# A change to a kernel

A Trainium2 kernel in raw Bass. Each change is traced through the code before it is run; then its result is given, and at the end why.

## The inputs

From the reference program:

~~~python
D_MODEL = 1024
BATCH = 1
SEQ = 1024
DEPTH = 1
DEC_BATCH = 1
DEC_SEQ = 64
PAST_LEN = 1024
CHUNK = 64
Q_BLOCK = 128
H_A = 8
DH_A = 64
H_B = 4
DH_B = 64
DV_B = 2 * DH_B
W_A = H_A * DH_A
W_B = H_B * DV_B
D_FF = 2816
CONV_W = 3
EPS = 1e-6
LAYER_IDX = 1
LAMBDA_INIT = 0.8 - 0.6 * math.exp(-0.3 * (LAYER_IDX - 1))
ALIBI_SLOPES = np.array([2.0 ** (-8.0 * (i + 1) / H_B) for i in range(H_B)], dtype=np.float32)
SPLIT_POINTS = [W_A, 2 * W_A, 3 * W_A, 3 * W_A + H_A,
                3 * W_A + H_A + W_B, 3 * W_A + H_A + 2 * W_B, 3 * W_A + H_A + 3 * W_B,
                3 * W_A + H_A + 3 * W_B + D_MODEL]
N_IN = 3 * W_A + H_A + 3 * W_B + 2 * D_MODEL
kernel_name = 'hybrid_fox_diff_convffn_stream_step'
_drawn_inputs = setup_inputs
def setup_inputs(seed: int = 0) -> dict:
    key = jax.random.key(seed)
    keys = jax.random.split(key, 28)
    def n(i, shape, scale):
        return scale * jax.random.normal(keys[i], shape, jnp.float32)
    return {
        'x_prompt': n(0, (BATCH, SEQ, D_MODEL), 1.0),
        'x_sample': n(1, (DEC_BATCH, DEC_SEQ, D_MODEL), 1.0),
        'cache_a_k': n(2, (DEC_BATCH, PAST_LEN, H_A, DH_A), 1.0),
        'cache_a_v': n(3, (DEC_BATCH, PAST_LEN, H_A, DH_A), 1.0),
        'cache_a_logf': jax.nn.log_sigmoid(2.0 + n(4, (DEC_BATCH, PAST_LEN, H_A), 1.0)),
        'cache_b_k': n(5, (DEC_BATCH, PAST_LEN, H_B, 2, DH_B), 1.0),
        'cache_b_v': n(6, (DEC_BATCH, PAST_LEN, H_B, DV_B), 1.0),
        'state_ffn_conv': n(7, (DEC_BATCH, CONV_W - 1, 2 * D_FF), 1.0),
        'g_attn': 1.0 + n(8, (D_MODEL,), 0.1),
        'w_in': n(9, (D_MODEL, N_IN), D_MODEL ** -0.5),
        'b_f': 2.0 + n(10, (H_A,), 0.5),
        'qn_a': 1.0 + n(11, (DH_A,), 0.1),
        'kn_a': 1.0 + n(12, (DH_A,), 0.1),
        'qn_b': 1.0 + n(13, (DH_B,), 0.1),
        'kn_b': 1.0 + n(14, (DH_B,), 0.1),
        'lambda_q1': n(15, (DH_B,), 0.1),
        'lambda_k1': n(16, (DH_B,), 0.1),
        'lambda_q2': n(17, (DH_B,), 0.1),
        'lambda_k2': n(18, (DH_B,), 0.1),
        'subln_b': 1.0 + n(19, (DV_B,), 0.1),
        'w_oa': n(20, (W_A, D_MODEL), W_A ** -0.5),
        'w_ob': n(21, (W_B, D_MODEL), W_B ** -0.5),
        'w_out': n(22, (D_MODEL, D_MODEL), D_MODEL ** -0.5),
        'g_ffn': 1.0 + n(23, (D_MODEL,), 0.1),
        'w_up': n(24, (D_MODEL, 2 * D_FF), D_MODEL ** -0.5),
        'conv_w': n(25, (CONV_W, 2 * D_FF), CONV_W ** -0.5),
        'conv_b': n(26, (2 * D_FF,), 0.01),
        'w_down': n(27, (D_FF, D_MODEL), D_FF ** -0.5),
    }
def setup_inputs(seed=0):
    import zlib
    import numpy as np
    out = dict(_drawn_inputs(seed))
    spreads = {}
    factors = {'cache_a_logf': 4.407, 'qn_a': 3.28, 'lambda_k2': 4.028, 'conv_b': 8.0}
    for name, (base, spread) in spreads.items():
        noise = np.random.default_rng([zlib.crc32(name.encode()), seed]).standard_normal(out[name].shape)
        drawn = base * np.exp(spread * noise) if base else spread * noise
        out[name] = __import__('jax').numpy.asarray(drawn.astype(out[name].dtype))
    for name, factor in factors.items():
        out[name] = (out[name] * factor).astype(out[name].dtype)
    return out
~~~

## The kernel

This version passes the check below. Parts that the changes do not touch are left out, as marked.

~~~python
import math
from contextlib import ExitStack
import numpy as np
import concourse.bass as bass
from concourse import mybir
F32 = mybir.dt.float32
F32R = mybir.dt.float32r
I32 = mybir.dt.int32
ALU = mybir.AluOpType
ACT = mybir.ActivationFunctionType
AX = mybir.AxisListType.X
P = 128
D = 1024
T_P = 1024
T_S = 64
T = T_P + T_S
PAST = 1024
KB = D // P
DH = 64
H_A = 8
# ... lines 21 to 26 left out
BIG = 2.0 ** 100
# ... lines 28 to 30 left out
Z_QB = 3 * W_A + H_A
Z_KB, Z_VB = Z_QB + W_B, Z_QB + 2 * W_B
Z_G = Z_QB + 3 * W_B
UNITS = 8
TILES = [7, 8, 6, 5, 4, 3, 2, 1, 0]
# ... lines 36 to 58 stand in the diff
             **{a: [("L", b)] for a, b in WEIGHTS_AFTER[nxt].items()}}
    pending = []
    plan = [("GS",)]
    def jobs(names):
        for n in names:
            if n == "SPLIT":
                plan.append((n,))
            elif n[0] == "/":
                plan.append(("HALF", n[1:]))
            else:
                plan.append(("J", n))
                plan.extend(then.get(n, []))
                pending.extend(later.get(n, []))
    def flush():
        plan.extend(pending)
        pending.clear()
    plan.append(("S", 7, 0))
# ... lines 76 to 82 stand in the diff
    for n, i in enumerate(TILES):
        after = TILES[n + 1] if n + 1 < NT else None
        g = gaps[i]
        plan.append(("T", i, 0))
        if after is not None:
            plan.append(("S", after, 0))
# ... lines 89 to 94 stand in the diff
            plan.append(("S", after, 1))
        jobs(g[1])
        if kind == "A":
            plan.append(("AV", i, 1))
            flush()
        elif after is not None:
            plan.append(("C", after))
    plan.append(("OFIN",))
    flush()
    jobs(end)
    assert not pending
    return plan
WEIGHTS_AFTER = {True: {"Q0": "K", "K0": "V", "V2": "G0", "G00": "G1"}, False: {"G00": "G1"}}
BLOCKS = {True: ["Q", "K", "V", "G0", "G1"], False: ["G0", "G1"]}
SLOT = {"FIRST": 0, "Q": 0, "K": 1, "V": 0, "G0": 0, "G1": 1}
def plan_index(plan):
    job, s, grp = {}, {}, {}
# ... lines 112 to 121 left out
def build(nc, ins, outs):
# ... lines 123 to 126 left out
    (y_p, y_s, p_ak, p_av, p_alogf, p_bk, p_bv, p_conv, s_ak, s_av, s_alogf, s_bk, s_bv, s_conv) = outs
    w_in_v = w_in.rearrange("(k p) n -> p k n", p=P)
    col = lambda a, t: a.rearrange("o (t p) (u h) d -> u (o p) t (h d)", t=t, h=2)
    def heads(a, tiles):
        if len(a.shape) == 5:
            return a.rearrange("o (t p) u m d -> u (o p) t (m d)", t=tiles)
        if a.shape[3] == P:
            return a.rearrange("o (t p) u d -> u (o p) t d", t=tiles)
        return a.rearrange("o (t p) (u h) d -> u (o p) t (h d)", t=tiles, h=2)
# ... lines 136 to 138 left out
    c_scr = nc.dram_tensor("c_scr", (2, H_A, T), F32).ap()
# ... lines 140 to 143 left out
    ident = sb("ident", [P, P])
# ... lines 145 to 166 left out
    banks = [pb(f"bank{i}", [P, 512]) for i in range(2)]
# ... lines 168 to 172 left out
    ring_d = [banks[0], banks[1], psO]
    three = [psS[:, 512 * c:512 * c + CHUNKS[c][1]] for c in range(3)]
    sb_n, _ = alloc(xact)
    xn = [sb_n("xn_hi", [P, KB, T], F32R), sb_n("xn_lo", [P, KB, T], F32R)]
    wraw = sb_n("wraw", [P, KB, P])
# ... lines 178 to 184 stand in the diff
    x_tm = sb1("x_tm", [P, NT, D])
    xT = sb1("xT", [P, KB, T])
    sq1 = [sb1(f"sq1_{i}", [P, T]) for i in range(2)]
# ... lines 188 to 194 stand in the diff
    clog_tm = sb1("clog_tm", [P, 8, H_A])
    clog = sb1("clog", [H_A, PAST])
    s1.close()
    s1b = ExitStack()
    sb1b, _ = alloc(s1b)
# ... lines 200 to 207 left out
    sb2, _ = alloc(s2)
    qs = [sb2(f"q_{'hl'[h]}", [P, T], F32R) for h in range(2)]
    ks = [sb2(f"k_{'hl'[h]}", [P, T], F32R) for h in range(2)]
    v_hl = sb2("v_hl", [P, NT, 2, P], F32R)
    kcs = [sb2(f"kc_{'hl'[h]}", [P, PAST], F32R) for h in range(2)]
    vc_hl = sb2("vc_hl", [P, 8, 2, P], F32R)
    zq, zk, zv = (sb2(n, [P, T]) for n in ("zq", "zk", "zv"))
# ... lines 215 to 226 stand in the diff
    s2.close()
    xact.close()
    s3 = ExitStack()
    sb3, _ = alloc(s3)
    wraw3 = [sb3(f"wraw3_{s}", [P, KB, P]) for s in range(2)]
# ... lines 232 to 278 left out
    S = {n: sem(n) for n in names}
    def wait(e, name, value):
        if isinstance(value, int) and value <= 0:
            return
        e.wait_ge(S[name], value)
    def hold(e, name, value, own):
        if isinstance(value, int) and value <= 0:
            return
        e.wait_ge(S[name], value)
        e.sem_inc(S[own], 1)
# ... lines 289 to 293 left out
    J1 = {n: i + 1 for i, n in enumerate(JOBS1)}
# ... lines 295 to 315 left out
    def _(sp):
        sp.dma_start(x_tm[:, 0:8, :], x_p.rearrange("o (t p) d -> (o p) t d", p=P)).then_inc(S["ld_x"], 16)
        sp.dma_start(x_tm[0:T_S, 8, :], x_s[0]).then_inc(S["ld_xs"], 16)
        def load_w(dst, b, src):
            wait(sp, "wl_d", b - 1)
            sp.dma_start(dst, src).then_inc(S["wraw_s"], 16)
        for n, c in enumerate([Z_F, Z_QA, Z_KA, Z_VA]):
            load_w(wraw[:], n + 1, w_in_v[:, :, c:c + P])
        def cols(base, first, u):
# ... lines 325 to 327 left out
            lo = base - first * P
# ... lines 329 to 340 left out
        wait(sp, "pj_f", J_PRO + 7 * J_UNIT + INDEX["B", False][0]["G12"])
# ... lines 342 to 356 left out
        base, f0 = 8, 0
        up = w_up.rearrange("(k p) (h j c) -> j h p k c", p=P, c=P, h=2)
        dn = w_down.rearrange("(k p) (i s c) -> i s p k c", p=P, c=P, s=2)
        for ng in GROUPS:
            with sp.Fori(0, ng) as i:
                for s in range(2):
                    sp.wait_ge(S["w3l"], i * 2 + (2 * base + s - 1))
                    sp.dma_start(wraw3[s][:], up[i + f0][s]).then_inc(S[f"w3_s{s}"], 16)
            base += ng
            with sp.Fori(0, 4) as i:
                for s in range(2):
                    sp.wait_ge(S["w3l"], i * 2 + (2 * base + s - 1))
                    sp.dma_start(wraw3[s][:, 0:ng, :], dn[i][s][:, f0:f0 + ng, :]).then_inc(S[f"w3_s{s}"], 16)
            base += 4
            f0 += ng
    @block.gpsimd
    def _(pool):
        pool.memset(ident[:], 0.0).then_inc(S["idt"], 1)
        pool.wait_ge(S["idt"], 1)
        pool.affine_select(out=ident[:], in_=ident[:], compare_op=ALU.not_equal, fill=1.0, base=0,
# ... lines 377 to 383 stand in the diff
        pool.memset(half_ones[DH:P, DH:P], 1.0 / DH).then_inc(S["cst"], 1)
        pool.wait_ge(S["cst"], 5)
        pool.memset(maskf[:], 0.0).then_inc(S["msk"], 1)
        pool.wait_ge(S["msk"], 1)
        pool.affine_select(out=maskf[:], in_=maskf[:], compare_op=ALU.is_ge, fill=BIG, base=0,
                           pattern=[[-1, P]], channel_multiplier=1).then_inc(S["msk"], 1)
# ... lines 390 to 394 left out
        for i, g in enumerate((qn_a, kn_a, qn_b, kn_b)):
            for h in range(2):
                pool.dma_start(small[DH * h:DH * h + DH, 1 + i:2 + i],
                               g.rearrange("(p a) -> p a", a=1)).then_inc(S["ld_small"], 16)
        pool.dma_start(sub_g, subln.rearrange("(p a) -> p a", a=1)).then_inc(S["ld_small"], 16)
        pool.dma_start(bf_t, b_f.rearrange("(p a) -> p a", a=1)).then_inc(S["ld_small"], 16)
        for i, l in enumerate((l_q1, l_k1, l_q2, l_k2)):
            pool.dma_start(lamv[:, i, :], l.rearrange("(a d) -> a d", a=1).broadcast_to([P, DH])).then_inc(S["ld_small"], 16)
        pool.dma_start(clog_tm[:], c_alogf.rearrange("o (t p) h -> (o p) t h", p=P)).then_inc(S["ld_clog"], 16)
# ... lines 404 to 409 stand in the diff
        pool.dma_start(c_scr[0, :, 0:T_P], csum[:, 0, 0:T_P]).then_inc(S["c_out"], 16)
        pool.dma_start(c_scr[1], csum[:, 1, :]).then_inc(S["c_out"], 16)
        pool.wait_ge(S["lfT_e"], 1)
        pool.dma_start(p_alogf.rearrange("o (t p) h -> (o p) t h", p=P), lf_tm[:, 0:8, :]).then_inc(S["lf_out"], 16)
        pool.dma_start(s_alogf[0], lf_tm[0:T_S, 8, :]).then_inc(S["lf_out"], 16)
# ... lines 415 to 450 stand in the diff
            for g in range(2):
# ... lines 452 to 457 stand in the diff
        units(pool, body)
        pool.wait_ge(S["pj_f"], J_PRO + 7 * J_UNIT + INDEX["B", False][0]["G12"])
        pool.wait_ge(S["st_o"], 16 * 7)
        pool.dma_start(o_all[:, 0:7, :], o_scr[0:7].rearrange("u p t -> p u t")).then_inc(S["ld_o0"], 16)
        pool.wait_ge(S["pj_d"], J_PRO + 7 * J_UNIT + INDEX["B", False][0]["OT2"])
# ... lines 463 to 486 left out
        with pool.Fori(0, 4) as i:
            for s in range(2):
                hold(pool, "yT_free", i * 6 + (3 * s + 6), "hold_pool")
                pool.dma_start(yp[i][s], y_tm[s][:, 0:8, :]).then_inc(S[f"y_o{s}"], 16)
                pool.dma_start(ys[i][s], y_tm[s][0:T_S, 8, :]).then_inc(S[f"y_o{s}"], 16)
        for name, value in (("lf_out", 32), ("st_v", 32 * 8), ("st_k", 32 * 8), ("edge_o", 32),
                            ("y_o0", 128), ("y_o1", 128)):
            pool.wait_ge(S[name], value)
    @block.tensor
    def _(pe):
        def mm(out, w, x, first, last, **kw):
            return pe.matmul(out, w, x, start=first, stop=last, **kw)
        def split_product(out, ws, xs, kblocks, tok, lo=0, hi=None):
# ... lines 500 to 534 left out
        for t in range(8):
            r = pe.transpose(psT[0:H_A, P * t:P * t + P], clog_tm[:, t, :], ident[:])
        r.then_inc(S["clT_f"], 1)
        def proj(bank, block_no, slot, c, lo, hi):
            if c == 0 and lo == 0:
                pe.wait_ge(S["wl_d"], block_no)
            c0, m = CHUNKS[c]
            return split_product(bank[:, 0:m], wsp[slot], xn, range(KB), slice(c0, c0 + m), lo, hi)
        def transposed(bank, src, tiles, tail_rows=T_S):
            for j, t in enumerate(tiles):
                n = T_S if t == 8 else P
                r = pe.transpose(bank[0:n, P * j:P * j + P], src[:, P * t:P * t + n], ident[:])
            return r
        def job(name, n, idx, base_of, U=None, lo=0, hi=None):
            bank = banks[(idx - 1) % 2]
            if lo == 0:
                wait(pe, "pj_d", n - 2)
                if U is not None and U.nxt:
                    for x in range(2):
                        if idx - 2 == U.job[f"KC{x}"]:
                            pe.wait_ge(S["kcl_d"], U.u * 2 + (3 + x))
            kind, c = name[:-1], int(name[-1])
            if kind in ("F", "Q", "K", "V", "G0", "G1"):
                if U is None:
                    no, slot = PROLOGUE_BLOCKS[kind]
                else:
                    no, slot = U.block(kind), SLOT[kind]
                    if idx <= 2 and lo == 0:
                        pe.wait_ge(S["kcl_d"], U.u * 2 + 2)
                r = proj(bank, no, slot, c, lo, hi)
                if hi is not None:
                    return
            elif kind == "SS":
                pe.wait_ge(S["pj_d"], base_of("QK"[c] + "2"))
                if U is None and c == 0:
                    pe.wait_ge(S["cst"], 5)
                for t in range(NT):
                    m = T_S if t == 8 else P
                    r = mm(bank[0:m, 2 * t:2 * t + 2], (sqq, sqk)[c][:, P * t:P * t + m], half_ones[:, 0:P:DH], True, True)
            elif kind in ("NQ", "NK"):
                if name == "NQ0":
                    pe.wait_ge(S["rt_d"], 1 if U is None else U.u + 2)
                pe.sem_inc(S["hold_pe"], 1)
                for j, t in enumerate(TGROUPS[c]):
                    m = T_S if t == 8 else P
                    for h in range(2):
                        src = root[0:m, t, "QK".index(kind[1]), h:h + 1].broadcast_to([m, DH])
                        r = mm(bank[DH * h:DH * h + DH, P * j:P * j + m], src, ident[0:m, 0:m], True, True)
            elif kind == "VT":
                pe.wait_ge(S["pj_d"], base_of("V2"))
                r = transposed(bank, zv, TGROUPS[c])
            elif kind == "KT":
                pe.wait_ge(S["norm_d"], 1 if U is None else U.u + 2)
                r = transposed(bank, zk, TGROUPS[c])
# ... lines 589 to 595 stand in the diff
                else:
                    pe.wait_ge(S["of_d"], U.u - 3)
                for j, t in enumerate(TGROUPS[c]):
                    r = pe.transpose(bank[:, P * j:P * j + P], o_tm[:, t, :], ident[:])
            r.then_inc(S["pj_f"], 1)
        for it in PROLOGUE_PLAN:
            if isinstance(it, str):
                if it == "F0":
                    pe.wait_ge(S["wl_d"], 1)
                    for k in range(KB):
                        pe.wait_ge(S["xl_s"], k + 1)
                        for c in range(2):
                            r = proj(banks[c], 1, PROLOGUE_BLOCKS["F"][1], c, 3 * k, 3 * k + 3)
                            if k == KB - 1:
                                r.then_inc(S["pj_f"], 1)
# ... lines 611 to 618 left out
        def body(U):
            u = U.u
            begun = None
            for it in U.plan:
                if it[0] in ("HALF", "J"):
                    idx = U.job[it[1]]
                    lo, hi = (12 if it[1] == begun else 0), (12 if it[0] == "HALF" else None)
                    job(it[1], U.j0 + idx, idx, lambda name: U.j0 + U.job[name], U, lo, hi)
                    begun = it[1] if it[0] == "HALF" else None
                elif it[0] == "S":
                    i, m = it[1:]
                    s = U.s[i, m]
                    wait(pe, "s_d", U.s0 + (s - 1))
# ... lines 632 to 636 left out
                    if i == 8:
                        q0, parts = T - P, [(kcs, 0, 512, 0), (kcs, 512, 512, 512), (ks, T_P, T_S, T_P)]
                        if m == 0:
                            pe.wait_ge(S["kcl_d"], u * 2 + 2)
# ... lines 641 to 652 left out
                    r.then_inc(S["s_f"], 1)
                elif it[0] == "T":
                    i, m = it[1:]
                    g = U.g0 + U.grp[i, m]
                    if U.kind == "A":
                        pe.wait_ge(S["p_d"], U.s0 + U.s[i, m])
# ... lines 659 to 734 left out
        for gi, ng in enumerate(GROUPS):
# ... lines 736 to 762 left out
            def down(i):
                for s in range(2):
# ... lines 765 to 769 left out
                    if isinstance(i, int) and s == 0:
                        pe.wait_ge(S["edge_d"], 2 * FB)
                        for x in range(2):
                            pe.transpose(psT[0:4 * FB, 512 * x:512 * x + P],
                                         edges[:, 2 * x:2 * x + 2, :].rearrange("p r b -> p (r b)"),
                                         ident[:]).then_inc(S["edgeT_f"], 1)
# ... lines 776 to 779 left out
                    if final:
                        if s == 0:
                            pe.wait_ge(S["edgeT_e"], 2)
                        for part, out in enumerate((psT[:, 0:512], psT[:, 512:1024], psS[:, 0:512])):
# ... lines 784 to 787 left out
                            for j, t in enumerate(TGROUPS[part]):
                                n = T_S if t == 8 else P
                                r = pe.transpose(out[0:n, P * j:P * j + P], y_blk[s][:, P * t:P * t + n], ident[:])
# ... lines 791 to 796 left out
    @block.scalar
    def _(act):
        def copy(out, in_, **kw):
            return act.activation(out, in_, ACT.Copy, **kw)
        act.wait_ge(S["idt"], 2)
# ... lines 802 to 809 stand in the diff
                act.wait_ge(S[used_sem], used)
            return value
        for k in range(KB):
            for part, (a, b, src) in enumerate(((0, 512, psT[:, 0:512]), (512, 1024, psT[:, 512:1024]), (1024, T, psO[:, 0:T_S]))):
                act.wait_ge(S["xT_f"], 3 * k + part + 1)
# ... lines 815 to 821 left out
        def w_high(slot, number, sem_name=None, value=None):
            act.wait_ge(S["wraw_s"], number * 16)
            if sem_name:
                act.wait_ge(S[sem_name], value)
# ... lines 826 to 834 left out
        def evacuate(name, n, idx, base_of, U=None):
            bank = banks[(idx - 1) % 2]
            kind, c = name[:-1], int(name[-1])
            u = 0 if U is None else U.u + 1
            act.wait_ge(S["pj_f"], n)
# ... lines 840 to 846 left out
            elif kind in ("Q", "K"):
                z, q = (zq, sqq) if kind == "Q" else (zk, sqk)
                if c == 0:
                    if U is None:
                        act.wait_ge(S["x_out"], 16 * KB)
                        act.wait_ge(S["xl_s"], KB)
# ... lines 853 to 864 left out
            elif kind == "SS":
                r = copy(meansq[:, 0:8, c, :], bank[:, 0:16].rearrange("p (t h) -> p t h", h=2))
                r = copy(meansq[0:T_S, 8, c, :], bank[0:T_S, 16:18])
            elif kind in ("NQ", "NK"):
                t0, m = TGROUPS[c][0] * P, (3 * P if c < 2 else 2 * P + T_S)
                r = copy((sqq if kind == "NQ" else sqk)[:, t0:t0 + m], bank[:, 0:m])
            elif kind in ("VT", "KT"):
                dst = v_tm if kind == "VT" else k_tm
                if c == 0 and U is not None:
# ... lines 874 to 876 left out
                    else:
                        act.wait_ge(S["st_k"], U.u * 32 + 32)
                whole = 3 if c < 2 else 2
                r = copy(dst[:, 3 * c:3 * c + whole, :], bank[:, 0:whole * P].rearrange("p (t c) -> p t c", c=P))
                if c == 2:
# ... lines 882 to 888 stand in the diff
                if c == 0 and not U.nxt:
                    act.wait_ge(S[f"st_g{g}"], U.u * 16)
                if c == 0 and U.nxt and g == 1:
                    act.wait_ge(S["norm_d"], U.u + 2)
                r = act.activation(gate_st[g][:, tok], src, ACT.Tanh, scale=0.5)
            elif kind == "OT":
                if c == 0:
                    act.wait_ge(S["vcl_d"], U.u + 1)
                kw = {} if U.kind == "A" else {"scale": sub_g}
                whole = (3 if c < 2 else 2) * P
                r = copy(oT_st[:, 3 * P * c:3 * P * c + whole], bank[:, 0:whole], **kw)
                if c == 2:
                    r = copy(oT_st[:, T_P:T], bank[:, 2 * P + DH:3 * P], **kw)
            r.then_inc(S["pj_d"], 1)
        def norm_roots(U=None):
            act.wait_ge(S["pj_d"], J1["SS1"] if U is None else U.j0 + U.job["SS1"])
            if U is None:
                act.wait_ge(S["ms_pad"], 1)
            else:
                act.wait_ge(S["pj_f"], U.j0)
            act.activation(root[:], meansq[:], ACT.Sqrt, bias=eps_t).then_inc(S["sq_rt"], 1)
        def split_qkv(U=None):
            if U is None:
# ... lines 912 to 914 left out
                act.wait_ge(S["pj_d"], J1["VT2"])
                act.wait_ge(S["vpad"], 1)
            else:
                act.wait_ge(S["norm_d"], U.u + 2)
                act.wait_ge(S["s_f"], U.s0 + 18)
                act.wait_ge(S["av_f"], U.g0 + (18 if U.kind == "A" else 9))
                act.wait_ge(S["pj_d"], U.j0 + U.job["VT2"])
# ... lines 922 to 924 left out
        for it in PROLOGUE_PLAN:
            if isinstance(it, str):
                evacuate(it, J1[it], J1[it], lambda name: J1[name])
                if it == "V2":
                    act.wait_ge(S["lfT_f"], 1)
                    copy(lf_tm[:, 0:8, :], psO[:, 0:64].rearrange("p (t h) -> p t h", h=8))
                    copy(lf_tm[0:T_S, 8, :], psO[0:T_S, 64:72]).then_inc(S["lfT_e"], 1)
            elif it[0] == "FORGET":
                act.wait_ge(S["lam_v"], 3)
                act.activation(lamt[:, 130:132], lamt[:, 128:130], ACT.Exp).then_inc(S["lam_a"], 1)
                act.wait_ge(S["pj_d"], J1["F2"])
                act.activation(fa[:], fz[:], ACT.Abs).then_inc(S["fz_e"], 1)
# ... lines 937 to 949 left out
        def body(U):
            u = U.u
            for it in U.plan:
                if it[0] == "J":
                    idx = U.job[it[1]]
# ... lines 955 to 959 left out
                elif it[0] == "S":
                    i, m = it[1:]
                    n = keys_of(i)
                    act.wait_ge(S["s_d"], U.s0 + U.s[i, m])
# ... lines 964 to 975 left out
                elif it[0] == "AV":
# ... lines 977 to 979 left out
                    if U.kind == "A":
                        act.wait_ge(S["rd_d"], g)
                        part = o_tm[:, i, DH * m:DH * m + DH]
# ... lines 983 to 986 left out
                elif it[0] == "H":
                    name = it[1]
                    before = {"K": U.j0, "V": U.j0 + U.job.get("Q2", 0), "G0": U.j0 + U.job.get("V2", 0),
                              "G1": U.j0 + U.job.get("K2", 0), "FIRST": U.j0 + U.job["G02"]}[name]
                    w_high(SLOT[name], U.block(name), "pj_f", before)
                elif it[0] == "ROOT":
# ... lines 993 to 998 stand in the diff
        units(act, body)
        def w3_high(s, loaded, sem_name, value):
            act.wait_ge(S[f"w3_s{s}"], loaded)
            wait(act, sem_name, value)
            copy(wsp3[s][0][:], wraw3[s][:]).then_inc(S["w3h"], 1)
        last = J_PRO + 7 * J_UNIT
        w3_high(0, 32, "pj_f", last + INDEX["B", False][0]["G12"])
        w3_high(1, 32, "pj_f", last)
        act.wait_ge(S["st_o"], 128)
        act.wait_ge(S["st_v"], 256)
        act.wait_ge(S["st_k"], 256)
# ... lines 1010 to 1044 left out
        for gi, ng in enumerate(GROUPS):
            if gi:
                act.wait_ge(S["dn_f"], 24 * gi)
            with act.Fori(0, ng) as i:
                done = i * 6 + 6 * f0
                for h in range(2):
                    act.wait_ge(S["u_free"], i * 2 + (2 * f0 + h + 1))
                    copy(ub[h][:, T_P + 2:T_P + 4], state[:, i + (f0 + FB * h), :]).then_inc(S["state_d"], 1)
# ... lines 1053 to 1065 left out
                copy(gsp[0][:, i, T_P:T], ct[1][:, T_P + 2:TU - 2]).then_inc(S["gh_d"], 1)
# ... lines 1067 to 1073 left out
            def down(i):
                for s in range(2):
# ... lines 1076 to 1079 left out
                    if final:
                        wait(act, f"y_o{s}", i * 32)
                        for part in range(3):
                            act.wait_ge(S["yT_f"], i * 6 + (3 * s + part + 1))
                            bank = (psT[:, 0:512], psT[:, 512:1024], psS[:, 0:512])[part]
# ... lines 1085 to 1100 left out
    def _(dve):
# ... lines 1102 to 1104 left out
            ins.then_inc(S["dchain"], 1)
            dve.wait_ge(S["dchain"], chain[0])
        def high_of(t):
            return t.bitcast(F32)
        def rest(out, in_, high):
# ... lines 1110 to 1117 stand in the diff
            dve.tensor_tensor(sq1[k % 2][:], xT[:, k, :], xT[:, k, :], ALU.mult).then_inc(S["sq_d"], 1)
        dve.wait_ge(S["ld_small"], 16 * 14)
        dve.tensor_scalar(gq_a, gq_a, -DH ** -0.5, None, ALU.mult)
        dve.tensor_scalar(gq_b, gq_b, -DH ** -0.5, None, ALU.mult)
        dve.tensor_scalar(sub_g, sub_g, 1.0 - LAMBDA_INIT, None, ALU.mult).then_inc(S["small_d"], 1)
        dve.tensor_tensor(lamt[:, 0:DH], lamv[:, 0, :], lamv[:, 1, :], ALU.mult).then_inc(S["lam_v"], 1)
        dve.tensor_tensor(lamt[:, DH:2 * DH], lamv[:, 2, :], lamv[:, 3, :], ALU.mult).then_inc(S["lam_v"], 1)
# ... lines 1125 to 1132 left out
        def x_scaled(k):
            wait(dve, "xh_s", k - 1)
            dve.scalar_tensor_tensor(sq1[k % 2][:], xT[:, k, :], gain_attn[:, k:k + 1], rstd1[:],
                                     ALU.mult, ALU.mult).then_inc(S["xh_d"], 1)
        def x_low(k):
            dve.wait_ge(S["xh_s"], k + 1)
            rest(xn[1][:, k, :], sq1[k % 2][:], xn[0][:, k, :]).then_inc(S["xl_s"], 1)
# ... lines 1140 to 1143 left out
        for k in range(1, KB):
            if k >= 2:
                dve.wait_ge(S["xl_s"], k - 1)
# ... lines 1147 to 1150 left out
        def invert_roots(U=None):
            dve.wait_ge(S["sq_rt"], 1 if U is None else U.u + 2)
            dve.reciprocal(root[:], root[:]).then_inc(S["rt_d"], 1)
        def normalize(U=None):
            kind = "A" if U is None else U.next_kind
            for name, z, q, g in (("NQ2", zq, sqq, gq_a if kind == "A" else gq_b),
                                  ("NK2", zk, sqk, gk_a if kind == "A" else gk_b)):
                dve.wait_ge(S["pj_d"], J1[name] if U is None else U.j0 + U.job[name])
                r = dve.scalar_tensor_tensor(z[:], z[:], g, q[:], ALU.mult, ALU.mult)
            r.then_inc(S["norm_d"], 1)
        def split_qkv(U=None):
# ... lines 1162 to 1168 left out
        def cached_k_low(n, bank, c):
            dve.wait_ge(S["pj_d"], n)
            rest(kcs[1][:, 512 * c:512 * c + 512], bank[:], kcs[0][:, 512 * c:512 * c + 512]).then_inc(S["kcl_d"], 1)
        LINKS = 12
        for it in PROLOGUE_PLAN:
# ... lines 1174 to 1176 left out
            elif it[0] == "FORGET":
# ... lines 1178 to 1187 left out
                dve.tensor_tensor_scan(csum[:, 0, 0:T_P], fones[:, 0:T_P], logf[:, 0:T_P], 0.0,
                                       ALU.mult, ALU.add).then_inc(S["csum_d"], 1)
                dve.tensor_tensor_scan(csum[:, 1, 0:PAST], fones[:, 0:PAST], clog[:], 0.0,
                                       ALU.mult, ALU.add).then_inc(S["csum_d"], 1)
                dve.wait_ge(S["csum_d"], 2)
                dve.tensor_tensor_scan(csum[:, 1, PAST:T], fones[:, PAST:T], logf[:, T_P:T],
                                       csum[:, 1, PAST - 1:PAST], ALU.mult, ALU.add).then_inc(S["csum_d"], 1)
# ... lines 1195 to 1199 left out
            elif it[0] == "NORM":
                invert_roots()
            elif it[0] == "SCALE":
                normalize()
            elif it[0] == "SPLIT":
                split_qkv()
        def body(U):
            u = U.u
            links = 0 if U.kind == "A" else u * LINKS - 4 * LINKS
            n_link = 0
            order = [it for it in U.plan]
            for it in order:
                if it[0] == "J" and it[1][:2] == "KC":
                    idx = U.job[it[1]]
# ... lines 1214 to 1220 stand in the diff
                    dve.wait_ge(S["vch_d"], u + 1)
                    rest(vc_hl[:, :, 1, :], vc_raw, vc_hl[:, :, 0, :]).then_inc(S["vcl_d"], 1)
                elif it[0] == "S":
                    i, m = it[1:]
                    n = keys_of(i)
                    if U.kind == "A":
                        if (i, m) == (7, 0):
                            dve.wait_ge(S["ld_cum"], u * 64 + 64)
                        term = (cum_s if i == 8 else cum_p)[m][:, 0:n]
                    else:
                        term = dist[:, 0:T] if i == 8 else dist[:, T - n:T]
                    hold(dve, "s_f", U.s0 + U.s[i, m], "hold_dve")
                    dve.tensor_tensor_reduce(out=sc[m][:, 0:n], in0=psS[:, 0:n], in1=term, scale=1.0, scalar=3e38,
                                             op0=ALU.add, op1=ALU.min, accum_out=smin[:, m:m + 1]
                                             ).then_inc(S["s_d"], 1)
                elif it[0] == "C":
                    i, n = it[1], keys_of(it[1])
                    c = U.grp[i, 0]
                    dve.wait_ge(S["p_d"], U.s0 + U.s[i, 1])
                    dve.reciprocal(inv0[:, i:i + 1], den[:, 0:1])
                    dve.reciprocal(rden[:, 1:2], den[:, 1:2]).then_inc(S["dch"], 1)
                    n_link += 1
                    dve.wait_ge(S["dch"], links + n_link)
                    dve.scalar_tensor_tensor(rden[:, 0:1], rden[:, 1:2], neg_lam, den[:, 0:1],
                                             ALU.mult, ALU.mult).then_inc(S["rd_d"], 1)
                    dve.wait_ge(S["rd_d"], 72 + c + (u * 9 - 36))
                    dve.scalar_tensor_tensor(sc[0][:, 0:n], sc[1][:, 0:n], rden[:, 0:1], sc[0][:, 0:n],
                                             ALU.mult, ALU.add).then_inc(S["cb_d"], 1)
# ... lines 1249 to 1259 left out
                elif it[0] == "AV":
# ... lines 1261 to 1263 left out
                    if U.grp[i, m] == 1 and (not isinstance(u, int) or u > 0):
                        dve.wait_ge(S["pj_f"], U.j0)
                    w = DH if U.kind == "A" else P
                    dve.tensor_reduce(out=o_tm[:, i, w * m:w * m + w], in_=psO[:, 0:2 * w].rearrange("p (a d) -> p d a", a=2),
                                      axis=AX, op=ALU.add).then_inc(S["o_d"], 1)
                elif it[0] == "L":
                    w_low(SLOT[it[1]], U.block(it[1]))
                elif it[0] == "RD":
                    invert_roots(U)
                elif it[0] == "SCALE":
# ... lines 1274 to 1279 stand in the diff
                    dve.wait_ge(S["dch"], links + n_link + 1)
                    dve.tensor_tensor(rsub, rsub, inv0[:], ALU.mult).then_inc(S["dch"], 1)
                    n_link += 2
                    dve.wait_ge(S["dch"], links + n_link)
                    dve.tensor_tensor(o_tm[:], o_tm[:], rsub.rearrange("p (t a) -> p t a", a=1).broadcast_to([P, NT, P]),
                                      ALU.mult).then_inc(S["of_d"], 1)
            assert not U.nxt or n_link == (0 if U.kind == "A" else LINKS)
# ... lines 1287 to 1327 left out
        for k in range(KB):
            dve.wait_ge(S["x2h"], k + 1)
            dve.scalar_tensor_tensor(x2s[1][:, k, :], x1[:, k, :], gain_ffn[:, k:k + 1], high_of(x2s[0][:, k, :]),
                                     ALU.mult, ALU.subtract).then_inc(S["x2l"], 1)
# ... lines 1332 to 1339 left out
        for gi, ng in enumerate(GROUPS):
            with dve.Fori(0, ng) as i:
                for h in range(2):
# ... lines 1343 to 1355 left out
                    dve.scalar_tensor_tensor(ct[h][:], ub[h][:, 1:TU - 1], taps[1][:, bass.ds(b, 1)], ct[h][:],
                                             ALU.mult, ALU.add).then_inc(S["c1_d"], 1)
# ... lines 1358 to 1362 left out
                    dve.scalar_tensor_tensor(ct[h][:], ub[h][:, 0:TU - 2], taps[0][:, bass.ds(b, 1)], ct[h][:],
                                             ALU.mult, ALU.add).then_inc(S["u_free"], 1)
# ... lines 1365 to 1369 left out
                dve.tensor_tensor(ct[1][:], ct[0][:], ct[1][:], ALU.mult).then_inc(S["gm_d"], 1)
                dve.wait_ge(S["gh_d"], i + (f0 + 1))
                rest(gsp[1][:, i, 0:T_P], ct[1][:, 0:T_P], gsp[0][:, i, 0:T_P])
                rest(gsp[1][:, i, T_P:T], ct[1][:, T_P + 2:TU - 2], gsp[0][:, i, T_P:T]).then_inc(S["gl_free"], 1)
# ... lines 1374 to 1405 left out
def kernel(**inputs):
# ... lines 1407 to 1412 left out
    for name in _INS:
        a = _np.ascontiguousarray(inputs[name])
        arrays[f"in_{name}"] = a
        ins.append(nc.dram_tensor(f"in_{name}", a.shape, _mybir.dt.from_np(a.dtype), kind="ExternalInput").ap())
    for i, shape in enumerate(_OUTS):
        outs.append(nc.dram_tensor(f"out_{i}", shape, _mybir.dt.float32, kind="ExternalOutput").ap())
# ... lines 1419 to 1421 left out
~~~

## The check

Each version is built for the chip and then run in the instruction-level simulator with its race detector on. The run must end, and the outputs must be finite and agree with the reference within bounds. A version can fail by a data race, a semaphore race, a deadlock, NaN or inf, wrong values, a read of memory that it has not written, or a refusal by the build. The simulator fills memory that was never written with NaN and refuses most reads of bytes that still belong to an earlier tile. The race detector takes semaphore waits and drains, with what follows from them, as order. Queue order serves between TensorE's matmuls and transposes, except in the row-tile case below; on another engine it does not order a compute instruction's write after an earlier compute instruction's read, whatever the distance. It also counts as data races, when nothing orders them, two engines on one PSUM bank and 32-partition quadrant, reads included; two matmuls from different row tiles of one tiling mode into one bank and quadrant; and two Pool instructions in which different Q7 cores both read or both write the same 16 partitions, the cores being counted from each operand's start partition. A wait on an engine's compute instruction covers its earlier compute instructions. Most reads of SBUF or PSUM bytes last written under another tensor's name are refused, padding included.

## Change 1, to the kernel above

~~~diff
--- before.py
+++ after.py
@@ -36,23 +36,23 @@
 GROUPS = [6, 6, 5, 5]
 PASSES = [(0, 0), (0, 1), (1, 0)]
 PROLOGUE_PLAN = [("W", "F"), ("W", "Q"), "F0", "F1", "F2", ("FORGET",), ("W", "K"), "Q0", "Q1", "Q2", ("W", "V"),
-                 "K0", "K1", "K2", "SS0", "SS1", ("NORM",), "V0", "NQ0", "NQ1", "NQ2", "NK0", "NK1", "NK2", ("SCALE",),
-                 "V1", "KT0", "KT1", "KT2", "V2", "VT0", "VT1", "VT2", ("SPLIT",), "KC0", "KC1", ("WFIRST",)]
+                 "K0", "K1", "K2", "KC0", "KC1", "SS0", "SS1", ("NORM",), "V0", "NQ0", "NQ1", "NQ2", "NK0", "NK1", "NK2", ("SCALE",),
+                 "V1", "KT0", "KT1", "KT2", "V2", "VT0", "VT1", "VT2", ("SPLIT",), ("WFIRST",)]
 PROLOGUE_JOBS = [x for x in PROLOGUE_PLAN if isinstance(x, str)]
 PROLOGUE_BLOCKS = {"F": (1, 1), "Q": (2, 0), "K": (3, 1), "V": (4, 0)}
 def unit_plan(kind, nxt):
     if kind == "A":
         gaps = {-1: [["Q0"], ["Q1"]], 7: [["Q2"], ["SS0", "K0"]], 8: [["K1"], ["K2"]], 6: [["SS1", "V0"], ["V1"]],
                 5: [["V2"], ["NQ0", "NQ1"]], 4: [["VT0", "VT1"], ["VT2", "NQ2"]], 3: [["G00"], ["NK0", "NK1"]],
-                2: [["G01"], ["NK2"]], 1: [["G02"], ["KT0", "KT1"]], 0: [["G10"], ["KT2"]]}
+                2: [["G01"], ["NK2", "KC0"]], 1: [["G02"], ["KT0", "KT1"]], 0: [["G10"], ["KT2", "KC1"]]}
     elif nxt:
-        gaps = {-1: [["Q0"], ["Q1"]], 7: [["Q2"], ["K0"]], 8: [["SS0"], ["K1"]], 6: [["K2"], ["SS1", "V0"]],
+        gaps = {-1: [["Q0"], ["Q1"]], 7: [["Q2"], ["K0"]], 8: [["SS0", "KC0"], ["K1"]], 6: [["K2"], ["SS1", "V0"]],
                 5: [["V1"], ["V2"]], 4: [["VT0", "VT1"], ["VT2", "G00"]], 3: [["NQ0", "NQ1"], ["G01"]],
-                2: [["NQ2", "NK0"], ["G02"]], 1: [["NK1", "NK2"], ["G10"]], 0: [["KT0", "KT1"], ["KT2"]]}
+                2: [["NQ2", "NK0"], ["G02"]], 1: [["NK1", "NK2"], ["G10"]], 0: [["KT0", "KT1"], ["KT2", "KC1"]]}
     else:
         gaps = {-1: [["G00"], []], 7: [[], ["G01"]], 8: [["/G02"], ["G02"]], 6: [[], ["G10"]], 5: [[], ["G11"]],
                 4: [[], ["G12"]], 3: [[], []], 2: [[], []], 1: [[], []], 0: [[], []]}
-    end = ["SPLIT", "G11", "G12", "KC0", "KC1", "OT0", "OT1", "OT2"] if nxt else ["OT0", "OT1", "OT2"]
+    end = ["SPLIT", "G11", "G12", "OT0", "OT1", "OT2"] if nxt else ["OT0", "OT1", "OT2"]
     then = {"SS1": [("ROOT",)], "NK2": [], **({"G02": [("H", "FIRST")]} if nxt else {}),
             **{a: [("H", b)] for a, b in WEIGHTS_AFTER[nxt].items()}}
     later = {"SS1": [("RD",)], "NK2": [("SCALE",)], **({"G02": [("L", "FIRST")]} if nxt else {}),
@@ -76,7 +76,6 @@
     jobs(gaps[-1][0])
     plan.append(("S", 7, 1))
     jobs(gaps[-1][1])
-    plan.append(("VC",))
     flush()
     if kind == "B":
         plan.append(("C", 7))
@@ -89,6 +88,8 @@
         jobs(g[0])
         plan.append(("AV", i, 0))
         flush()
+        if i == TILES[0]:
+            plan.append(("VC",))
         if kind == "A":
             plan.append(("T", i, 1))
         if after is not None:
@@ -178,7 +179,6 @@
     wsp = [[sb_n(f"w_{'hl'[h]}{s}", [P, KB, P], F32R) for h in range(2)] for s in range(2)]
     ident_r = sb_n("ident_r", [P, P], F32R)
     mask_r = sb_n("mask_r", [P, P], F32R)
-    dist = sb_n("dist", [P, T])
     half_ones = sb_n("half_ones", [P, P])
     s1 = ExitStack()
     sb1, _ = alloc(s1)
@@ -188,7 +188,6 @@
     rstd1 = sb1("rstd1", [P, T])
     rows = sb1("rows", [44, 8, P])
     all_ones = sb1("all_ones", [P, P])
-    dist_i = sb1("dist_i", [P, T], I32)
     lamv = sb1("lamv", [P, 4, DH])
     lamt = sb1("lamt", [P, 2 * DH + 4])
     maskf = sb1("maskf", [P, P])
@@ -215,12 +214,14 @@
     sqq, sqk = (sb2(n, [P, T]) for n in ("sqq", "sqk"))
     v_tm = sb2("v_tm", [P, NT, P])
     k_tm = sb2("k_tm", [P, NT, P])
+    kc_tm = sb2("kc_tm", [P, 8, P])
     o_tm = sb2("o_tm", [P, NT, P])
     junk = sb2("junk", [P, P])
     sc = [sb2(f"sc{m}", [P, T]) for m in range(2)]
     pt = [sb2(f"pT_{'hl'[h]}", [P, NT, P], F32R) for h in range(2)]
     cum_p = [sb2(f"cum_p{m}", [P, T_P]) for m in range(2)]
     cum_s = [sb2(f"cum_s{m}", [P, T]) for m in range(2)]
+    dist, dist_i = cum_s[0][:], cum_s[1][:].bitcast(I32)
     vc_raw = sqk[:, 0:PAST].rearrange("p (t c) -> p t c", c=P)
     gate_st = [zv, sqq]
     oT_st = sqk
@@ -377,7 +378,6 @@
                            pattern=[[-1, P]], channel_multiplier=1).then_inc(S["idt"], 1)
         pool.memset(all_ones[:], 1.0 / D).then_inc(S["cst"], 1)
         pool.memset(eps_t, EPS).then_inc(S["cst"], 1)
-        pool.iota(dist_i[:], pattern=[[-1, T]], base=T - P, channel_multiplier=1).then_inc(S["dst"], 1)
         pool.memset(half_ones[:], 0.0).then_inc(S["cst"], 1)
         pool.wait_ge(S["cst"], 3)
         pool.memset(half_ones[0:DH, 0:DH], 1.0 / DH).then_inc(S["cst"], 1)
@@ -404,6 +404,22 @@
         for k in range(KB):
             pool.wait_ge(S["xT_e"], 3 * k + 3)
             pool.dma_start(x_scr[k], xT[:, k, :]).then_inc(S["x_out"], 16)
+        def store_kv(which, to, un, tile, count):
+            hold(pool, "pj_d", count, "hold_pool")
+            a, b = {("A", "v"): (p_av, s_av), ("A", "k"): (p_ak, s_ak),
+                    ("B", "v"): (p_bv, s_bv), ("B", "k"): (p_bk, s_bk)}[to, which]
+            pool.dma_start(heads(a, 8)[un], tile[:, 0:8, :]).then_inc(S["st_" + which], 16)
+            pool.dma_start(heads(b, 1)[un], tile[0:T_S, 8:9, :]).then_inc(S["st_" + which], 16)
+        def load_kc(to, un):
+            pool.dma_start(kc_tm[:], heads(c_ak if to == "A" else c_bk, 8)[un]).then_inc(S["ld_kc"], 16)
+        def load_cum(un):
+            for m in range(2):
+                cu = lambda a: c_scr[a].rearrange("(u m) t -> u m t", m=2)[un][m:m + 1, :]
+                pool.dma_start(cum_p[m][:], cu(0)[:, 0:T_P].broadcast_to([P, T_P])).then_inc(S["ld_cum"], 16)
+                pool.dma_start(cum_s[m][:], cu(1).broadcast_to([P, T])).then_inc(S["ld_cum"], 16)
+        pool.wait_ge(S["x_out"], 16 * KB)
+        pool.wait_ge(S["xl_s"], KB)
+        load_kc("A", 0)
         pool.wait_ge(S["fchain"], 1)
         pool.memset(fones[:], 1.0).then_inc(S["pool1"], 1)
         pool.wait_ge(S["csum_d"], 3)
@@ -415,36 +431,23 @@
         pool.wait_ge(S["x_out"], 16 * KB)
         pool.wait_ge(S["xl_s"], KB)
         pool.memset(v_tm[DH:P, 8, :], 0.0).then_inc(S["vpad"], 1)
-        def store_kv(which, to, un, tile, count):
-            hold(pool, "pj_d", count, "hold_pool")
-            a, b = {("A", "v"): (p_av, s_av), ("A", "k"): (p_ak, s_ak),
-                    ("B", "v"): (p_bv, s_bv), ("B", "k"): (p_bk, s_bk)}[to, which]
-            pool.dma_start(heads(a, 8)[un], tile[:, 0:8, :]).then_inc(S["st_" + which], 16)
-            pool.dma_start(heads(b, 1)[un], tile[0:T_S, 8:9, :]).then_inc(S["st_" + which], 16)
-        def load_kc(to, un, value):
-            hold(pool, "st_k", value, "hold_pool")
-            pool.dma_start(k_tm[:, 0:8, :], heads(c_ak if to == "A" else c_bk, 8)[un]).then_inc(S["ld_kc"], 16)
-        def load_cum(un):
-            for m in range(2):
-                cu = lambda a: c_scr[a].rearrange("(u m) t -> u m t", m=2)[un][m:m + 1, :]
-                pool.dma_start(cum_p[m][:], cu(0)[:, 0:T_P].broadcast_to([P, T_P])).then_inc(S["ld_cum"], 16)
-                pool.dma_start(cum_s[m][:], cu(1).broadcast_to([P, T])).then_inc(S["ld_cum"], 16)
+        store_kv("k", "A", 0, k_tm, J1["KT2"])
         store_kv("v", "A", 0, v_tm, J1["VT2"])
-        store_kv("k", "A", 0, k_tm, J1["KT2"])
-        load_kc("A", 0, 32)
         pool.wait_ge(S["c_out"], 32)
         load_cum(0)
         def body(U):
             u, loc = U.u, (U.u if U.kind == "A" else U.u - 4)
+            if U.nxt:
+                nk = U.next_kind
+                un = (0 if nk != U.kind else loc + 1)
+                hold(pool, "pj_f", U.j0, "hold_pool")
+                load_kc(nk, un)
             hold(pool, "st_o", u * 16, "hold_pool")
             hold(pool, "norm_d", u + 1, "hold_pool")
             pool.dma_start(vc_raw, heads(c_av if U.kind == "A" else c_bv, 8)[loc]).then_inc(S["ld_vc"], 16)
             if U.nxt:
-                nk = U.next_kind
-                un = (0 if nk != U.kind else loc + 1)
                 store_kv("v", nk, un, v_tm, U.j0 + U.job["VT2"])
                 store_kv("k", nk, un, k_tm, U.j0 + U.job["KT2"])
-                load_kc(nk, un, u * 32 + 64)
                 if nk == "A":
                     hold(pool, "s_d", U.s0 + 18, "hold_pool")
                     load_cum(un)
@@ -452,6 +455,9 @@
                 hold(pool, "pj_d", U.j0 + U.job[f"G{g}2"], "hold_pool")
                 pool.dma_start(gate_scr.rearrange("(u g) p t -> u g p t", g=2)[u][g], gate_st[g][:]
                                ).then_inc(S[f"st_g{g}"], 16)
+                if g == 0 and U.kind == "A" and U.next_kind == "B":
+                    pool.wait_ge(S["s_d"], U.s0 + 18)
+                    pool.iota(dist_i, pattern=[[-1, T]], base=T - P, channel_multiplier=1).then_inc(S["dst"], 1)
                 if g == 0 and U.nxt:
                     hold(pool, "pj_d", U.j0 + U.job["OT2"], "hold_pool")
                     pool.dma_start(o_scr[u], oT_st[:]).then_inc(S["st_o"], 16)
@@ -589,7 +595,7 @@
             elif kind == "KC":
                 pe.wait_ge(S["ld_kc"], 16 if U is None else U.u * 16 + 32)
                 for j in range(4):
-                    r = pe.transpose(bank[:, P * j:P * j + P], k_tm[:, 4 * c + j, :], ident[:])
+                    r = pe.transpose(bank[:, P * j:P * j + P], kc_tm[:, 4 * c + j, :], ident[:])
             elif kind == "OT":
                 if U.kind == "A":
                     pe.wait_ge(S["om_d"], U.g0 + 18)
@@ -802,8 +808,6 @@
         copy(ident_r[:], ident[:]).then_inc(S["idr"], 1)
         act.wait_ge(S["msk"], 2)
         copy(mask_r[:], maskf[:]).then_inc(S["idr"], 1)
-        act.wait_ge(S["dst"], 1)
-        act.activation(dist[:], dist_i[:], ACT.Abs).then_inc(S["dst_a"], 1)
         def split_w(value, used_sem, used):
             act.wait_ge(S["wraw_s"], value * 16)
             if used_sem:
@@ -882,7 +886,7 @@
                     r = copy(dst[0:T_S, 8, :], bank[0:T_S, 2 * P:3 * P])
             elif kind == "KC":
                 if U is not None:
-                    act.wait_ge(S["s_f"], U.s0 + 18)
+                    act.wait_ge(S["s_f"], U.s0 + U.s[8, 1])
                 r = copy(kcs[0][:, 512 * c:512 * c + 512], bank[:])
             elif kind in ("G0", "G1"):
                 g = int(kind[1])
@@ -993,6 +997,9 @@
                     norm_roots(U)
                 elif it[0] == "SPLIT":
                     split_qkv(U)
+                    if U.kind == "A" and U.next_kind == "B":
+                        act.wait_ge(S["dst"], 1)
+                        act.activation(dist, dist_i, ACT.Abs).then_inc(S["dst_a"], 1)
                 elif it[0] == "OFIN" and U.kind == "B":
                     act.wait_ge(S["om_d"], U.g0 + 9)
                     act.activation(rsub, sumsq, ACT.Sqrt, bias=eps_t, scale=1.0 / P).then_inc(S["rs_d"], 1)
@@ -1110,8 +1117,6 @@
             return dve.tensor_tensor(out, in_, high_of(high), ALU.subtract)
         dve.memset(one_t, 1.0)
         dve.memset(meansq[:, 8, :, :], 1.0).then_inc(S["ms_pad"], 1)
-        dve.wait_ge(S["dst_a"], 1)
-        dve.memset(dist[0:DH, T - DH:T], BIG).then_inc(S["dst_m"], 1)
         for k in range(KB):
             dve.wait_ge(S["xT_e"], 3 * k + 3)
             wait(dve, "ms_f", k - 1)
@@ -1214,7 +1219,7 @@
                     cached_k_low(U.j0 + idx, banks[(idx - 1) % 2], int(it[1][2]))
                 elif it[0] == "GS" and U.kind == "B":
                     dve.wait_ge(S["dst_m"], 1)
-                    dve.tensor_scalar(dist[:], dist[:], 0.25, None, ALU.mult).then_inc(S["dch"], 1)
+                    dve.tensor_scalar(dist, dist, 0.25, None, ALU.mult).then_inc(S["dch"], 1)
                     n_link += 1
                     dve.wait_ge(S["dch"], links + n_link)
                 elif it[0] == "VC":
@@ -1274,6 +1279,9 @@
                     normalize(U)
                 elif it[0] == "SPLIT":
                     split_qkv(U)
+                    if U.kind == "A" and U.next_kind == "B":
+                        dve.wait_ge(S["dst_a"], 1)
+                        dve.memset(dist[0:DH, T - DH:T], BIG).then_inc(S["dst_m"], 1)
                 elif it[0] == "OFIN" and U.kind == "B":
                     dve.wait_ge(S["rs_d"], u - 3)
                     dve.reciprocal(rsub, rsub).then_inc(S["dch"], 1)
~~~

### Trace

1. Hunks in order.
 - Plans: prologue `KC0`, `KC1` move from the tail to just after `K2`. In units they move from `end` into gaps 2/0 (kind A) or 8/0 (kind B). `("VC",)` moves from before the first flush to after `AV 7,0`.
 - Allocation: `dist` and `dist_i` go, `kc_tm` [P,8,P] arrives. `dist, dist_i` become views of `cum_s[0]`, `cum_s[1]`.
 - Pool: early iota removed; `load_kc` now fills `kc_tm`, without the `st_k` hold, early in the prologue and at the head of each unit. The k store now comes before the v store. The iota moves to the last A unit, after `s_d`.
 - PE: KC transposes read `kc_tm`.
 - ACT: early Abs removed; KC evacuation waits for `U.s[8, 1]`; Abs is added after the A-to-B `SPLIT`.
 - DVE: early memset of `dist` removed and added after the A-to-B `SPLIT`; `GS` uses the new view.

2. Space. `xact` loses T*4 = 4352 bytes and `s2` gains 8*128*4 = 4096, so the total with `s2` falls by 256 bytes. `s1` loses 4352 more. No growth, so no refusal from space.

3. Does `kc_tm` lie on live prologue data? Counting `s2` from its base: q, k 17408, v_hl to 26624, kcs to 34816, vc_hl to 43008, z's to 56064, sqq/sqk to 64768, v_tm to 69376, k_tm to 73984, kc_tm to 78080. In `s1`, x_tm ends at 36864, xT at 71680, and the two `sq1` buffers at 80384. If both stacks share that base, kc_tm covers parts of `sq1`. The last reader of `sq1` is `x_low`, which increments `xl_s`. The new lines `pool.wait_ge(S["x_out"], 16 * KB)` and `pool.wait_ge(S["xl_s"], KB)` stand before `load_kc("A", 0)`, so they cover it.

4. Can that load stall the forget chain? Pool then waits for `fchain`, sets `fones`, and waits for `csum_d` 3. FORGET stands before the K jobs in the plan, and KC0 on PE needs only `ld_kc` 16, already issued. No cycle appears.

5. Are the early prologue `kcs` writes safe against `s1b`? `kcs` sits at 26624 to 34816. The `s1b` allocations are among left-out lines, so the overlap with `csum` or `lf_tm` cannot be settled here.

6. Prologue bank numbers. The jobs are F0..F2 = 1..3, Q0..Q2 = 4..6, K0..K2 = 7..9, KC0 = 10, KC1 = 11, SS0 = 12, SS1 = 13, V0 = 14. `bank = banks[(idx - 1) % 2]` gives KC0 bank1, KC1 bank0, SS0 bank1, SS1 bank0.
 A KC bank has two readers. ACT does `r = copy(kcs[0][...], bank[:])` with `pj_d` +1. DVE does `dve.wait_ge(S["pj_d"], n)` and then `rest(kcs[1][...], bank[:], kcs[0][...])` with `kcl_d` +1. Is DVE's read finished before the bank is overwritten?

7. SS0 on PE, n = 12, U None. `wait(pe, "pj_d", n - 2)` asks for `pj_d` >= 10, which is ACT's KC0 evacuation. The `kcl_d` guard sits under `if U is not None and U.nxt:`, so it is skipped. The SS branch then does `pe.wait_ge(S["pj_d"], base_of("QK"[c] + "2"))`, i.e. Q2 = 6, and `cst` 5. It then runs `r = mm(bank[0:m, 2 * t:2 * t + 2], ...)` into bank1, columns 0..17, partitions 0..127.
 At `pj_d` = 10, DVE may begin reading all 512 columns of bank1 for KC0. The same value releases PE to write it, apart from KC1 ahead of it in the queue. KC1 waits for `pj_d` 9 and `ld_kc`, never for DVE.

8. Does another edge order them? PE's later waits on DVE include `rt_d` at NQ0 and `norm_d` at KT, both after SS0. ACT's SS0 evacuation waits for `pj_f`, which is PE to ACT. `xl_s` and the weight lows `wl_d` precede the read; the K block's own `wl_d` 3 is earlier than KC0's `pj_d`, and V0, needing block 4, is later than SS0. So no printed edge runs from the DVE read to the SS0 write. The PE loop's tail for prologue jobs (lines 611 to 618) and DVE's dispatch (1174 to 1176) are left out, but neither is changed by the diff.
 Formerly KC0 and KC1 came last, and the next users of those banks were unit 0's jobs 1 and 2, guarded by `if idx <= 2 and lo == 0: pe.wait_ge(S["kcl_d"], U.u * 2 + 2)`. The move takes the KC jobs away from that guard. SS1 (13) against KC1 (11) in bank0 has the same gap: `pj_d` 11 and K2 = 9 only. The Trainium skill's PSUM page says two engines on one bank and quadrant are not arbitrated and raise a collision, so the pair counts even beyond the shared bytes. It also endangers the values of `kcs[1]`.

9. Unit-level bank reuse. For idx-2 equal to KCx, PE waits for `U.u * 2 + (3 + x)`: after 2 from the prologue, unit 0's KC0 makes 3 and KC1 makes 4. A middle unit u=3 gives 9 and 10. This closes for every unit with a successor.

10. Unit `kc_tm` reuse: `hold(pool, "pj_f", U.j0, ...)` follows all earlier PE transposes, so reload is ordered; PE waits `u*16+32`, which is 32 for u=0 and 128 for u=6. `kcs` reuse: S 8,1 is issued inside tile 7's iteration, ahead of both new KC positions, and ACT waits for that score. Good.

11. `dist` on `cum_s`: in unit 3 Pool waits for `s_d` U.s0+18, after the last DVE read, then iota increments `dst`. ACT waits for `dst` 1, DVE for `dst_a` 1, GS for `dst_m` 1. No `load_cum` runs for a B successor. Pool reaches the iota through VT2, KT2 and G02, all before SPLIT, so the ACT wait does not close a cycle. The iota touches SBUF only, through an I32 view of equal width.

12. VC now follows AV 7,0, before K0 in gap 7's second half for A and B, so `vc_raw` in `sqk` is consumed in plan order ahead of K0's evacuation. ACT's own guard there is left out.

13. Weighing: units, `dist` and `kc_tm` close on printed waits. The prologue does not: SS0 in bank1 against DVE's KC0 read, then SS1 in bank0 against KC1, have no ordering semaphore. A detector that takes only waits and drains, with what follows from them, as order between two engines should report this regardless of timing. Stalls are not indicated, and altered values would only be a consequence. The forecast is a data race on a PSUM bank.

Verdict before the run: it fails with a data race (chance of passing: 5 in 100).

### Result

The version failed with a data race.

~~~text
PsumBankConflict: PSUM bank conflict (core 0): PE WRITE(bank1) and the earlier DVE READ(bank1) both use PSUM bank 1, partitions 0-31, and nothing orders them: the earlier instruction is DVE instruction #45 and engine PE is only synchronized with DVE instructions through #43.
Prior Instruction I-9788 : DVE TensorTensor wait:S[pj_d]>=10 out=[dt.float32r@kc_l_set:[[1024, 128], [1, 512]]] in=[dt.float32@bank1_set:[[512, 128], [1, 512]], dt.float32@kc_h_set:[[1024, 128], [1, 512]]] op=AluOpType.subtract  update:S[kcl_d]++1
Current Instruction I-1245 :  PE Matmult wait:S[cst]>=5 out=[dt.float32@bank1_set:[[512, 128], [1, 2]]] in=[dt.float32@half_ones_set:[[128, 128], [64, 2]], dt.float32@sqq_set:[[1088, 128], [1, 128]]] start_tensor_calc=True stop_tensor_calc=True tile_size=(128, 128) tile_position=(0, 0) 
~~~

## Trying a fix

Steps 6 to 8 found it: DVE #45, released by `pj_d` 10, reads bank1 for KC0 while the PE SS0 matmul, ordered only through DVE #43, writes it. SS1 against KC1 in bank0 is the same slip. Each gets its own `kcl_d` wait, 1 and 2.

~~~diff
--- before.py
+++ after.py
@@ -556,4 +556,8 @@
             if lo == 0:
                 wait(pe, "pj_d", n - 2)
+                if U is None:
+                    for x in range(2):
+                        if idx - 2 == J1[f"KC{x}"]:
+                            pe.wait_ge(S["kcl_d"], x + 1)
                 if U is not None and U.nxt:
                     for x in range(2):
~~~

SS0 now waits for `kcl_d` 1 and SS1 for 2, the increments of the two DVE reads. Both reads stand before SS0 in the plan and need only earlier jobs, so no cycle appears. KC1's increment follows KC0's on DVE, so the first wait is sound. The counts of the units stay as they are. The remaining risk is a hidden fault, such as an overlap of `kcs` with the left-out `s1b` tensors. Chance of passing: 80 in 100.

The patched version passed the check.

The passing run confirms that the two prologue waits remove the reported conflict and that no hidden fault fails the check; the patched version was not run on a chip. The patch cures the fault: SS0 and SS1 now follow the end of the DVE reads of their banks. It gives up only the unsafe overlap and keeps the whole change. The wait for SS1 was not tested alone.

## Why change 1 failed

The deciding rule comes from the check and the Trainium skill's PSUM page: two engines on one bank and 32-partition quadrant need an ordering edge. Before the change the next users of those banks were unit 0's first two jobs, guarded by `if idx <= 2 and lo == 0:`. On a chip the outcome would be a collision error with wrong data read if the two accesses meet, or `kcs[1]` computed from overwritten columns if the write comes before the read.

The trace in hindsight. Steps 6 to 8 decided it, with the job numbers, the bank parity and the `kcl_d` wait skipped for U None. Step 4 is false where it says "KC0 on PE needs only `ld_kc` 16"; with n = 10, `wait(pe, "pj_d", n - 2)` also asks for `pj_d` 8. No cycle follows from it. Step 1 is too broad about Pool: the k store comes before the v store only in the prologue, while in the units the v store still comes first, and `load_kc` stands at the head only of units with `U.nxt`. The second pair, SS1 against KC1 in bank0, is real in the code, and the patched version orders it. The passing run keeps the early load, the `dist` views and the moved jobs. It answers the doubts in steps 5 and 12, which rested on left-out lines, for the simulator only.

To carry over. When a job is moved in a plan whose jobs alternate between PSUM banks, list every reader of its bank, recount which job reuses that bank, and check that a wait, or a chain of waits, orders this job after each of those readers, in the prologue as well as in the units.
